# A change to a kernel

A Trainium2 kernel in raw Bass. Each change is traced through the code before it is run; then its result is given, and at the end why.

## The inputs

From the reference program:

~~~python
D_MODEL = 1024
BATCH = 1
SEQ = 128
DEPTH = 4
DEC_BATCH = 1
DEC_SEQ = 512
PAST_LEN = 256
GRID_W = 64
N_MIXERS = 3
N_POOL = (DEPTH + 2) // 3
N_HGRN = (DEPTH + 1) // 3
N_DIFF = DEPTH // 3
POOL_WINDOWS = (2, 4, 8, 16)
POOL_GROUP = D_MODEL // len(POOL_WINDOWS)
HGRN_EXPAND = 128
HGRN_HEADS = D_MODEL // HGRN_EXPAND
HGRN_DK = HGRN_EXPAND
HGRN_DV = D_MODEL // HGRN_HEADS
CHUNK = 32
DIFF_HEAD_DIM = 64
DIFF_HEADS = D_MODEL // (2 * DIFF_HEAD_DIM)
Q_BLOCK = 128
ROPE_BASE = 10000.0
D_FF = ((8 * D_MODEL // 3) + 127) // 128 * 128
CONV_W = 3
EPS = 1e-6
kernel_name = 'hybrid_diffusion_pool_hgrn2_diffattn_step'
F32 = jnp.float32
_drawn_inputs = setup_inputs
def setup_inputs(seed: int = 0) -> dict:
    key = jax.random.key(seed)
    ks = jax.random.split(key, 32)
    nrm = jax.random.normal
    d = D_MODEL
    return {
        'x_prompt': nrm(ks[0], (BATCH, SEQ, d), F32),
        'x_sample': nrm(ks[1], (DEC_BATCH, DEC_SEQ, d), F32),
        'state_hgrn': nrm(ks[2], (DEC_BATCH, N_HGRN, 2, HGRN_HEADS, HGRN_DK, HGRN_DV), F32),
        'cache_k': nrm(ks[3], (DEC_BATCH, N_DIFF, PAST_LEN, DIFF_HEADS, 2, DIFF_HEAD_DIM), F32),
        'cache_v': nrm(ks[4], (DEC_BATCH, N_DIFF, PAST_LEN, DIFF_HEADS, 2 * DIFF_HEAD_DIM), F32),
        'c': nrm(ks[5], (DEC_BATCH, d), F32),
        'c_ctx': nrm(ks[6], (d,), F32),
        'ada_w': nrm(ks[7], (DEPTH, d, 6 * d), F32) * (0.5 * d ** -0.5),
        'ada_b': nrm(ks[8], (DEPTH, 6 * d), F32) * 0.01,
        'norm1': 1.0 + 0.02 * nrm(ks[9], (DEPTH, d), F32),
        'norm2': 1.0 + 0.02 * nrm(ks[10], (DEPTH, d), F32),
        'final_norm': 1.0 + 0.02 * nrm(ks[11], (d,), F32),
        'pool_w': nrm(ks[12], (N_POOL, len(POOL_WINDOWS), POOL_GROUP, POOL_GROUP), F32) * POOL_GROUP ** -0.5,
        'pool_scale': 1.0 + 0.02 * nrm(ks[13], (N_POOL, d), F32),
        'hgrn_w_in': nrm(ks[14], (N_HGRN, d, 5 * d), F32) * d ** -0.5,
        'hgrn_lb': nrm(ks[15], (2, DEPTH, d), F32) * 0.5,
        'hgrn_norm': 1.0 + 0.02 * nrm(ks[16], (N_HGRN, HGRN_DV), F32),
        'hgrn_w_out': nrm(ks[17], (N_HGRN, d, d), F32) * d ** -0.5,
        'diff_w_in': nrm(ks[18], (N_DIFF, d, 3 * d), F32) * d ** -0.5,
        'diff_lambda': nrm(ks[19], (N_DIFF, 4, DIFF_HEAD_DIM), F32) * 0.1,
        'diff_subln': 1.0 + 0.02 * nrm(ks[20], (N_DIFF, 2 * DIFF_HEAD_DIM), F32),
        'diff_w_out': nrm(ks[21], (N_DIFF, d, d), F32) * d ** -0.5,
        'ffn_w_up': nrm(ks[22], (DEPTH, d, 2 * D_FF), F32) * d ** -0.5,
        'ffn_conv_w': nrm(ks[23], (DEPTH, CONV_W, CONV_W, 2 * D_FF), F32) * (1.0 / CONV_W),
        'ffn_conv_b': nrm(ks[24], (DEPTH, 2 * D_FF), F32) * 0.01,
        'ffn_w_down': nrm(ks[25], (DEPTH, D_FF, d), F32) * D_FF ** -0.5,
    }
def setup_inputs(seed=0):
    import zlib
    import numpy as np
    out = dict(_drawn_inputs(seed))
    spreads = {}
    factors = {'state_hgrn': 3.899,
     'norm2': 5.27,
     'final_norm': 7.848,
     'pool_scale': 6.048,
     'hgrn_norm': 33.468,
     'diff_lambda': 4.461,
     'diff_subln': 63.87,
     'ffn_conv_b': 8.0}
    for name, (base, spread) in spreads.items():
        noise = np.random.default_rng([zlib.crc32(name.encode()), seed]).standard_normal(out[name].shape)
        drawn = base * np.exp(spread * noise) if base else spread * noise
        out[name] = __import__('jax').numpy.asarray(drawn.astype(out[name].dtype))
    for name, factor in factors.items():
        out[name] = (out[name] * factor).astype(out[name].dtype)
    return out
~~~

## The kernel

This version passes the check below. Parts that the changes do not touch are left out, as marked.

~~~python
from contextlib import ExitStack
import math
import concourse.bass as bass
from concourse import mybir
F32 = mybir.dt.float32
F32R = mybir.dt.float32r
U32 = mybir.dt.uint32
ACT = mybir.ActivationFunctionType
ALU = mybir.AluOpType
AX = mybir.AxisListType
P = 128
D_MODEL = 1024
KT = D_MODEL // P
N_SAMPLE, N_PROMPT = 512, 128
T = N_SAMPLE + N_PROMPT
GRID_W = 64
ROWS = N_SAMPLE // GRID_W
DEPTH = 4
D_FF = ((8 * D_MODEL // 3) + 127) // 128 * 128
NPAIR = D_FF // P
HEADS = 8
LEVELS = 7
PAST = 256
EPS = 1e-6
KINDS = [i % 3 for i in range(DEPTH)]
CHUNKS_MOD = 48
RING_G = 10
SEGMENTS = [("up", 0, 10), ("down", 0, 8), ("up", 10, 8), ("down", 8, 4), ("up", 18, 2), ("up", 20, 2),
            ("down", 12, 6), ("down", 18, 4)]
RANGES = [(0, N_SAMPLE, 0), (N_SAMPLE, T, 1)]
BANK = 512
OUT = BANK - T // 2
HALVES = [(0, T // 2), (T // 2, T)]
SLOTS = 4
SCALE = 64 ** -0.5
MOD_AT = OUT + T
POOL_WINDOWS = (2, 4, 8, 16)
def tile_plan():
    plan = [("mod", 0, c, KT) for c in range(CHUNKS_MOD)]
    for layer, kind in enumerate(KINDS):
        mods = [("mod", layer + 1, c, KT) for c in range(CHUNKS_MOD)] if layer + 1 < DEPTH else []
        if kind == 1:
            for h in range(HEADS):
                plan += [("hgrn_in", layer, part * HEADS + h, KT) for part in (0, 3, 4, 1, 2)]
            plan += [("hgrn_out", layer, o, KT) for o in range(KT)]
        elif kind == 2:
            for h in range(HEADS):
                plan += [("diff_in", layer, part * HEADS + h, KT) for part in (0, 1, 2)]
            plan += [("diff_out", layer, o, KT) for o in range(KT)]
        for what, p0, n in SEGMENTS:
            if what == "up":
                for p in range(p0, p0 + n):
                    for index in (p, NPAIR + p):
                        plan += mods[:1] + [("up", layer, index, KT)]
                        mods = mods[1:]
            else:
                for o in range(KT):
                    if p0 + n == NPAIR and mods:
                        plan += mods[:1]
                        mods = mods[1:]
                    plan.append(("down", layer, (p0, n, o), n))
        assert not mods
    return plan
PLAN = tile_plan()
NTILES = len(PLAN)
NJOBS = sum(what != "mod" for what, *_ in PLAN)
def trunk(nc, dram):
    ctx = ExitStack()
    with ctx:
        def sb(name, shape, dt=F32):
            return ctx.enter_context(nc.sbuf_tensor(name, shape, dt))
        def sem(name):
            return ctx.enter_context(nc.semaphore(name))
# ... lines 74 to 79 left out
        w_lo = [sb(f"w_lo{j}", [P, KT * P], F32R) for j in range(SLOTS)]
        g_base = nc.sbuf_base
        g_hi = sb("g_hi", [P, RING_G, T], F32R)
        g_lo = sb("g_lo", [P, RING_G, T], F32R)
        sil_cond = sb("sil_cond", [P, KT * 2])
        cond = sb("cond", [P, KT, 4], F32R)
        mod = sb("mod", [P, 2, CHUNKS_MOD * 2])
        mod_b = sb("mod_b", [P, DEPTH, CHUNKS_MOD * 2])
        norms = sb("norms", [P, 2 * DEPTH + 1, KT * 2])
        mod_a = sb("mod_a", [P, KT * 2])
        norms_h = sb("norms_h", [P, 2])
        small = sb("small", [P, 32])
        ones_d = sb("ones_d", [P, P])
        ones_h = sb("ones_h", [P, P])
        ident = sb("ident", [P, P])
        unit = T * 4
        arena_base = nc.sbuf_base
        arena_size = 45 * 1024
        sb("arena", [P, arena_size // 4])
        U = T
        class Region:
            def __init__(self, name, spare=True):
                self.name, self.at, self.n = name, arena_base, 0
                self.spare = [g_base + 8 * unit, g_base + 9 * unit, g_base + 18 * unit, g_base + 19 * unit] if spare else []
            def __call__(self, what, elems, dt=F32):
                if self.spare and elems == U:
                    return nc.alloc_sbuf_tensor_at(f"{self.name}_{what}", [P, elems], dt, offset=self.spare.pop())
                a = nc.alloc_sbuf_tensor_at(f"{self.name}_{what}", [P, elems], dt, offset=self.at)
                self.at += elems * 4
                assert self.at <= arena_base + arena_size, (self.name, what, self.at - arena_base - arena_size)
                return a
        ffn = Region("ffn", spare=False)
        rstd = ffn("rstd", U)
        sq = [ffn("sq0", U), ffn("sq1", U)]
        hf = [ffn("hf0", U), ffn("hf1", U)]
        kept = ffn.at
        conv = ffn("conv", 2 * NPAIR * 10)
        acc_a, acc_v, sil = [[ffn(f"{what}{u}", U) for u in range(2)] for what in ("acc_a", "acc_v", "sil")]
        pool = Region("pool")
# ... lines 119 to 145 left out
        NK = N_SAMPLE + PAST
# ... lines 147 to 150 left out
        acc = [ctx.enter_context(nc.psum_tensor(f"acc{j}", [P, 1024], F32)) for j in range(SLOTS)]
# ... lines 152 to 155 left out
        hi_done, lo_done, job_done, job_used = sem("hi_done"), sem("lo_done"), sem("job_done"), sem("job_used")
# ... lines 157 to 162 left out
        mod_ready, mod_a_ready = sem("mod_ready"), sem("mod_a_ready")
# ... lines 164 to 180 left out
        y_ready, y_stored = sem("y_ready"), sem("y_stored")
        first, first_t, n = {}, {}, 0
        for t, (what, layer, index, nk) in enumerate(PLAN):
            if what != "mod":
                first.setdefault((what, layer), n)
                first_t.setdefault((what, layer), t)
                n += 1
        for layer in range(DEPTH):
            first_t["up", layer] -= layer + 1 < DEPTH
        POOL_LAYERS = [layer for layer in range(DEPTH) if KINDS[layer] == 0]
        pools = {layer: i for i, layer in enumerate(POOL_LAYERS)}
        mixer_loads, at = {}, 0
        for layer in range(DEPTH):
            at += 16 * (3, 2, 4)[KINDS[layer]]
            mixer_loads[layer] = at
        plain_norms = {2 * layer for layer in POOL_LAYERS}
        split_norms = [sum(1 for m in range(k) if m not in plain_norms) for k in range(2 * DEPTH + 2)]
        N_CONST = 6
        def x_updates(k):
            if k % 2 and KINDS[k // 2] == 0:
                return x_ready, KT * pools[k // 2]
            if k % 2:
                return job_used, first[("hgrn_out" if KINDS[k // 2] == 1 else "diff_out", k // 2)]
            layer = k // 2
            return job_used, first[("up", layer - 1)] + 2 * NPAIR + KT * (sum(what == "down" for what, *_ in SEGMENTS) - 1)
        wall, out_y = dram["wall"], dram["y"]
        def layer_parts():
            return [(layer, KINDS[layer]) for layer in range(DEPTH)]
        def segments(layer):
            n, t, k = first["up", layer], first_t["up", layer], (layer + 1) * CHUNKS_MOD
            for what, p0, count in SEGMENTS:
                mods = layer + 1 < DEPTH and (what == "up" or p0 + count == NPAIR)
                yield what, p0, count, n, t, mods, k
                jobs = 2 * count if what == "up" else KT
                n, t = n + jobs, t + jobs
                if mods:
                    t, k = t + (jobs if what == "up" else 4), k + jobs
        def loop(eng, iters, body):
            if iters == 1:
                body(0)
            else:
                with eng.Fori(0, iters) as i:
                    body(i)
        block = ctx.enter_context(nc.Block())
        @block.sync
        def _(sp):
# ... lines 227 to 229 left out
            sp.dma_start(mod_b[:], dram["ada_b"]).then_inc(bias_landed, 16)
            for dst, src in ((x[:], dram["x"]), (norms[:], dram["norms"]), (ones_d[:], dram["ones_d"]),
                             (ones_h[:], dram["ones_h"]), (ident[:], dram["ident"]), (norms_h[:], dram["norms_h"])):
                sp.dma_start(dst, src).then_inc(loaded, 16)
# ... lines 234 to 242 left out
        def _(pl):
            with pl.Fori(0, NTILES // SLOTS) as i:
                for j in range(SLOTS):
                    pl.wait_ge(hi_done, i * SLOTS + (j + 1))
                    nc.gpsimd.tensor_tensor(w_lo[j][:], w_raw[j][:], w_hi[j][:].bitcast(F32),
                                            ALU.subtract).then_inc(lo_done, 1)
        @block.tensor
        def _(pe):
            def product(out, terms, skip=False):
                for k, (a, b) in enumerate(terms):
                    mm = nc.tensor.matmul(out, a, b, start=(k == 0), stop=(k == len(terms) - 1), skip_group_check=skip)
                return mm
            def job(n, t, ps, j, nk, hi, lo, h_at=None):
                pe.wait_ge(lo_done, t + 1)
                if not (isinstance(n, int) and n < SLOTS):
                    pe.wait_ge(job_used, n - (SLOTS - 1))
                for c0, c1 in HALVES:
                    for k in range(nk):
# ... lines 261 to 265 left out
                        for u, (w, h) in enumerate(terms):
                            mm = nc.tensor.matmul(result[ps][:, c0:c1], w, h, start=(k == 0 and u == 0),
                                                  stop=(k == nk - 1 and u == 2))
                mm.then_inc(job_done, 1)
            def job_steps(n0, t0, a, b, depth, h_at=None):
                for step in range(a, b):
# ... lines 272 to 283 left out
                    if k == KT - 1:
                        mm.then_inc(job_done, 1)
            def mod_tile(t, j, ps, at=MOD_AT):
                pe.wait_ge(lo_done, t + 1)
                mm = product(acc[ps][:, at:at + 4], [(w[j][:, kt * P:(kt + 1) * P], cond[:, kt, :])
                                                             for kt in range(KT) for w in (w_hi, w_lo)])
                mm.then_inc(job_done, 1)
            def mod_tiles(i):
                for c in range(SLOTS):
                    if not (isinstance(i, int) and i == 0):
                        pe.wait_ge(mod_ready, i * SLOTS + (c - SLOTS + 1))
                    mod_tile(i * SLOTS + c, c, c)
            def norm(k, n_used):
                if n_used:
                    pe.wait_ge(job_used, n_used)
                for kt in range(KT):
                    pe.wait_ge(sq_done, KT * k + kt + 1)
                    for c0, c1 in HALVES:
                        mm = nc.tensor.matmul(result[0][:, c0:c1], ones_d[:], sq[kt % 2][:, c0:c1],
                                              start=(kt == 0), stop=(kt == KT - 1))
                    mm.then_inc(sq_used, 1)
            def head_norm(h0, ps):
                pe.wait_ge(osq_done, h0 + 1)
                for c0, c1, _ in RANGES:
                    mm = nc.tensor.matmul(ps[:, c0:c1], ones_h[:], sq[0][:, c0:c1], start=True, stop=True)
                mm.then_inc(oms_done, 1)
            def tokens(dst, src, tiles):
                for c in range(tiles):
                    mm = nc.tensor.transpose(dst[:, c * P:(c + 1) * P], src[:, c * P:(c + 1) * P], ident[:])
                return mm
            pe.wait_ge(silu_cond_done, 2)
            mod_tiles(0)
            with pe.Fori(1, CHUNKS_MOD // 8) as i:
                mod_tiles(i)
            pe.wait_ge(mod_ready, CHUNKS_MOD // 2)
            pe.wait_ge(loaded, 16 * N_CONST)
            hd = 0
            for layer, kind in layer_parts():
                n_used = first.get(("up", layer), 0) if kind == 0 else first[("hgrn_in" if kind == 1 else "diff_in", layer)]
                norm(2 * layer, n_used)
                if kind == 0:
                    pe.wait_ge(mixer_landed, mixer_loads[layer])
                    pe.wait_ge(sqrt_done, 2 * layer + 1)
                    for g in range(4):
                        if layer == 0 and g < 3:
                            for group in range(CHUNKS_MOD // 8 + 2 * g, CHUNKS_MOD // 8 + 2 * g + 2):
                                pe.wait_ge(mod_ready, SLOTS * group)
                                for c in range(SLOTS):
                                    mod_tile(SLOTS * group + c, c, 0, MOD_AT + 4 * c)
                        pe.wait_ge(pool_ready, KT * pools[layer] + 2 * g + 2)
                        for o in range(2):
                            u = 2 * g + o
                            j = 1 + u % 3
                            if u >= 3:
                                pe.wait_ge(x_ready, KT * pools[layer] + u - 2)
                            for c0, c1 in HALVES:
                                mm = product(result[j][:, c0:c1],
                                             [(pool_w[:, ((g * 2 + i) * 2 + o) * P:((g * 2 + i) * 2 + o + 1) * P],
                                               pool_d[:, 2 * g + i, c0:c1]) for i in range(2)])
                            mm.then_inc(pool_done, 1)
                elif kind == 1:
                    pe.wait_ge(mixer_landed, mixer_loads[layer])
                    n0, t0 = first[("hgrn_in", layer)], first_t[("hgrn_in", layer)]
                    job_steps(n0, t0, 0, 5 * KT, 2, KT * split_norms[2 * layer])
                    for h in range(HEADS):
                        def next_steps(point):
                            if h + 1 < HEADS:
                                job_steps(n0 + 5 * (h + 1), t0 + 5 * (h + 1), 4 * point, 4 * point + 4, 2)
# ... lines 352 to 355 left out
                        for level in range(LEVELS + 1):
# ... lines 357 to 365 left out
                            for c in range(5):
# ... lines 367 to 371 left out
                                def halves(t, half):
                                    return t[:, at].rearrange("p (b h m) -> p b h m", h=2, m=m)[:, :, half, :]
                                nc.tensor.matmul(halves(acc[s], 1), kf[:, at], halves(qf, 1), start=True, stop=True)
                                mm = nc.tensor.matmul(halves(acc[s], 0), kb[:, at], halves(qb, 0), start=True, stop=True)
# ... lines 376 to 409 left out
                    def scores_of(tile, kcache):
                        at = slice(tile * P, (tile + 1) * P)
                        for c in range(2):
                            rows = slice(64 * c, 64 * c + 64)
                            if tile < 4:
                                nc.tensor.matmul(acc[1 + c][:, 0:512], qr[rows, at], kr[rows, 0:512], start=True, stop=True)
                                mm = nc.tensor.matmul(acc[1 + c][:, 512:768], qr[rows, at], kcache[rows, :], start=True, stop=True)
                            else:
                                mm = nc.tensor.matmul(acc[1 + c][:, 0:P], qr[rows, at], kr[rows, at], start=True, stop=True)
                        mm.then_inc(sc_done, 1)
# ... lines 420 to 469 left out
                for what, p0, count, n, t, mods, k in segments(layer):
                    def body(i, what=what, p0=p0, count=count, n=n, t=t, mods=mods, begins=False):
                        per = 1 + mods
                        for j in range(SLOTS):
# ... lines 474 to 486 left out
                    if what == "up" and p0 == 0:
                        body(0, begins=True)
                        with pe.Fori(1, count // 2) as i:
                            body(i)
                    elif what == "up":
                        loop(pe, count // 2, body)
                    else:
                        pe.wait_ge(g_ready, g_at + p0 + count)
                        if mods:
                            body(0)
                            body(0, n=n + SLOTS, t=t + 2 * SLOTS, mods=False)
                        else:
                            loop(pe, 2, body)
            norm(2 * DEPTH, NJOBS)
        @block.scalar
        def _(act):
            steps = [0]
            def link(ins):
                ins.then_inc(act_step, 1)
                steps[0] += 1
                act.wait_ge(act_step, steps[0])
            def high(t, j):
                act.wait_ge(raw_landed[j], (t - j) * 4 + 16)
                if not (isinstance(t, int) and t < SLOTS):
                    act.wait_ge(job_done, t - (SLOTS - 1))
                nc.scalar.activation(w_hi[j][:], w_raw[j][:], ACT.Copy).then_inc(hi_done, 1)
            def ahead(t, j):
                if isinstance(t, int) and t + 3 >= NTILES:
                    return
                high(t + 3, (j + 3) % SLOTS)
            def ahead4(i, t):
                for j in range(SLOTS):
                    ahead(i * SLOTS + (t + j), j)
            def mixer_constants(layer):
                what = {0: ((inv, dram["inv"]), (pool_w, dram["pool_w"][pools.get(layer, 0)]),
                            (sg, dram["pool_scale"][pools.get(layer, 0)])),
                        1: ((masks, dram["masks"]), (lb_in, dram["lb"])),
                        2: ((cos, dram["cos"]), (sin, dram["sin"]), (turn, dram["turn"]), (lam_in, dram["lam"]))}[KINDS[layer]]
                for dst, src in what:
                    act.dma_start(dst[:], src).then_inc(mixer_landed, 16)
            def norm(k, plain):
                for kt in range(KT):
                    if k:
                        updated, before = x_updates(k)
                        act.wait_ge(updated, before + kt + 1)
                        if kt == 0:
                            act.wait_ge(h_full, KT * k)
                            if split_norms[k]:
                                act.wait_ge(h_ready, KT * split_norms[k])
                    if KT * k + kt >= 2:
                        act.wait_ge(sq_used, KT * k + kt - 1)
                    nc.scalar.activation(sq[kt % 2][:], x[:, kt, :], ACT.Square).then_inc(sq_done, 1)
                act.wait_ge(sq_used, KT * (k + 1))
                if k % 2 == 0 and k < 2 * DEPTH:
                    mixer_constants(k // 2)
                nc.scalar.activation(rstd[:], result[0], ACT.Sqrt, bias=EPS).then_inc(sqrt_done, 1)
                if k == 2 * DEPTH:
                    return
                layer, c0_b = k // 2, 24 * (k % 2)
                for kt in range(KT):
                    act.wait_ge(scaled, KT * k + kt + 1)
                    dst = pool_h[:, kt, :] if plain else h_hi[:, kt, :]
                    for c0, c1, row in RANGES:
                        b = 2 * (c0_b + kt) + row
                        ins = nc.scalar.activation(dst[:, c0:c1], sq[kt % 2][:, c0:c1], ACT.Identity,
                                                   bias=mod[:, layer % 2, b:b + 1])
                    ins.then_inc(h_full, 1)
            def head_norm(h0, src, ps, last, moved=False):
                act.wait_ge(*last)
                if h0:
                    act.wait_ge(o_ready, h0)
                nc.scalar.activation(sq[0][:], src[:, 0:T], ACT.Square).then_inc(osq_done, 1)
                if moved:
                    nc.scalar.activation(sq[1][:], src[:, 0:T], ACT.Copy).then_inc(o_moved, 1)
                act.wait_ge(oms_done, h0 + 1)
                nc.scalar.activation(rstd[:], ps[:, 0:T], ACT.Sqrt, bias=EPS).then_inc(osqrt_done, 1)
            def high_o(h0, h):
                act.wait_ge(o_full, h0 + 1)
                nc.scalar.activation(g_hi[:, h, :], sq[1][:], ACT.Copy).then_inc(o_rounded, 1)
            act.wait_ge(cond_landed, 16)
            nc.scalar.activation(sq[0][:, 0:2 * KT], sil_cond[:], ACT.Sigmoid).then_inc(act_step, 1)
            for j in range(3):
                high(j, j)
            act.wait_ge(silu_cond_done, 1)
            nc.scalar.activation(cond[:, :, 0:2], sil_cond[:].rearrange("p (k r) -> p k r", r=2), ACT.Copy).then_inc(act_step, 1)
            ahead4(0, 0)
            with act.Fori(1, CHUNKS_MOD // 8) as i:
                ahead4(i, 0)
            act.wait_ge(loaded, 16 * N_CONST)
            hd = 0
            for layer, kind in layer_parts():
                norm(2 * layer, kind == 0)
                if layer == 0:
                    with act.Fori(0, CHUNKS_MOD // 8) as i:
                        ahead4(i, CHUNKS_MOD // 2)
                if kind == 1:
                    n0, t0 = first[("hgrn_in", layer)], first_t[("hgrn_in", layer)]
                    act.wait_ge(lb_sem, 1)
                    nc.scalar.activation(lb_in[:], lb_in[:], ACT.Exp).then_inc(lb_sem, 1)
                    def project_head(h):
                        for part in range(5):
                            n, t = n0 + 5 * h + part, t0 + 5 * h + part
                            ahead(t, t % SLOTS)
                            if part in (1, 2, 4):
                                act.wait_ge(job_done, t + 1)
                                dst = {1: f_f, 2: f_b, 4: gates[h % 2]}[part]
                                if part == 1 and h:
                                    act.wait_ge(level_ready, (h - 1) * (LEVELS + 2) + 3)
                                nc.scalar.activation(dst[:], result[n % 2], ACT.Sigmoid).then_inc(sig_done, 1)
                    project_head(0)
                    for h in range(HEADS):
# ... lines 598 to 605 left out
                        hd += 1
                    t0 = first_t[("hgrn_out", layer)]
                    for o in range(KT):
                        ahead(t0 + o, (t0 + o) % SLOTS)
                elif kind == 2:
                    act.wait_ge(lam_sem, 1)
                    nc.scalar.activation(small[:, 2:4], small[:, 0:2], ACT.Exp).then_inc(lam_sem, 1)
                    n0, t0 = first[("diff_in", layer)], first_t[("diff_in", layer)]
                    qt = 0
                    for h in range(2):
# ... lines 616 to 619 left out
                    for h in range(HEADS):
# ... lines 621 to 624 left out
                        def exps(tile):
                            nk = NK if tile < 4 else P
                            act.wait_ge(mx_ready, 5 * h + tile + 1)
                            for c in range(2):
                                nc.scalar.activation(prob[c][:, 0:nk], acc[1 + c][:, 0:nk], ACT.Exp,
                                                     bias=small[:, 10 + c:11 + c], scale=SCALE,
                                                     accum_out=small[:, 12 + c:13 + c]).then_inc(exp_done, 1)
                        if h:
                            high_o(hd, h - 1)
# ... lines 634 to 658 left out
                for what, p0, count, n, t, mods, k in segments(layer):
                    per = 1 + mods
                    if what == "up":
                        def finish(d, side, slot):
                            if not (isinstance(d, int) and d < 2):
                                act.wait_ge(g_ready, d - 1)
                            nc.scalar.activation(sil[side][:], acc_a[side][:], ACT.Silu).then_inc(silu_done, 1)
                            act.wait_ge(gated, d + 1)
                            nc.scalar.activation(g_hi[:, slot, :], sil[side][:], ACT.Copy).then_inc(g_rounded, 1)
                        def body(i, fresh, n=n, t=t, p0=p0, per=per):
                            for pair in range(2):
                                p = i * 2 + (p0 + pair)
                                done = i * 2 + (g_at + p0 + pair)
                                for side in range(2):
                                    j = 2 * pair + side
                                    for u in range(per * j, per * j + per):
                                        tile = i * (SLOTS * per) + (t + u)
                                        ahead(tile, u % SLOTS)
                                    act.wait_ge(job_done, tile + 1)
                                    if not (isinstance(done, int) and done < 2):
                                        act.wait_ge(gated, done - 1)
# ... lines 680 to 692 left out
                        if layer == 0 and p0 == 0:
                            body(1, False)
                            start = 2
                        if count // 2 > start:
                            with act.Fori(start, count // 2) as i:
                                body(i, False)
                        if p0 != 18:
                            act.wait_ge(job_used, n + 2 * count - 1)
                            finish(g_at + p0 + count - 1, 1, (p0 + count - 1) % RING_G)
                    elif t + KT + 3 > NTILES:
                        for u in range(KT):
                            ahead(t + u, u % SLOTS)
                    else:
                        with act.Fori(0, 3 if mods else 2) as i:
                            ahead4(i, t)
            norm(2 * DEPTH, True)
            act.wait_ge(st_stored, 16 * HEADS)
            act.wait_ge(kv_stored, 32 * HEADS)
        @block.vector
        def _(dve):
            V = nc.vector
            steps = [0]
            def link(ins):
                ins.then_inc(dve_step, 1)
                steps[0] = steps[0] + 1
                dve.wait_ge(dve_step, steps[0])
            def linked_loop(iters, per, body, start=0):
                base = steps[0]
                if iters - start == 1:
                    body(start)
                    assert steps[0] == base + per
                    return
                with dve.Fori(start, iters) as i:
                    steps[0] = i * per + (base - start * per)
                    body(i)
                steps[0] = base + per * (iters - start)
            def mod_tile(k, ps, layer, at=MOD_AT):
                c = (k - layer * CHUNKS_MOD) * 2
                out = mod[:, layer % 2, bass.ds(c, 2)]
                link(V.tensor_tensor(out, acc[ps][:, at:at + 2], mod_b[:, layer, bass.ds(c, 2)], ALU.add))
                V.tensor_tensor(out, acc[ps][:, at + 2:at + 4], out, ALU.add).then_inc(mod_ready, 1)
            def norm(k, plain):
                layer = k // 2
                if k < 2 * DEPTH:
                    dve.wait_ge(mod_ready, (layer + 1) * CHUNKS_MOD if k else CHUNKS_MOD // 2)
                    s0 = 2 * (24 * (k % 2) + 8)
                    V.scalar_tensor_tensor(out=mod_a[:], in0=mod[:, layer % 2, s0:s0 + 2 * KT], scalar=1.0,
                                           in1=norms[:, k, :], op0=ALU.add, op1=ALU.mult).then_inc(mod_a_ready, 1)
                    dve.wait_ge(mod_a_ready, k + 1)
                dve.wait_ge(sqrt_done, k + 1)
                V.reciprocal(rstd[:], rstd[:]).then_inc(rstd_done, 1)
                dve.wait_ge(rstd_done, k + 1)
                for kt in range(KT):
                    if k == 2 * DEPTH:
                        V.scalar_tensor_tensor(out=pool_h[:, kt, :], in0=x[:, kt, :], scalar=norms[:, k, 2 * kt:2 * kt + 1],
                                               in1=rstd[:], op0=ALU.mult, op1=ALU.mult).then_inc(y_ready, 1)
                        continue
                    if kt >= 2 and plain:
                        dve.wait_ge(h_full, KT * k + kt - 1)
                    elif kt >= 2:
                        dve.wait_ge(h_ready, KT * split_norms[k] + kt - 1)
                    for c0, c1, row in RANGES:
                        ins = V.scalar_tensor_tensor(out=sq[kt % 2][:, c0:c1], in0=x[:, kt, c0:c1],
                                                     scalar=mod_a[:, 2 * kt + row:2 * kt + row + 1],
                                                     in1=rstd[:, c0:c1], op0=ALU.mult, op1=ALU.mult)
                    ins.then_inc(scaled, 1)
                    if not plain and kt >= 1:
                        low_h(k, kt - 1)
                if k < 2 * DEPTH and not plain:
                    low_h(k, KT - 1)
            def low_h(k, kt):
                dve.wait_ge(h_full, KT * k + kt + 1)
                layer, c0_b = k // 2, 24 * (k % 2)
                for c0, c1, row in RANGES:
                    b = 2 * (c0_b + kt) + row
                    ins = V.scalar_tensor_tensor(out=h_lo[:, kt, c0:c1], in0=sq[kt % 2][:, c0:c1],
                                                 scalar=mod[:, layer % 2, b:b + 1], in1=h_hi[:, kt, c0:c1].bitcast(F32),
                                                 op0=ALU.add, op1=ALU.subtract)
                ins.then_inc(h_ready, 1)
            def add_x(o, src, scalars, at):
                for c0, c1, row in RANGES:
                    ins = V.scalar_tensor_tensor(out=x[:, o, c0:c1], in0=src[:, c0:c1],
                                                 scalar=scalars[:, bass.ds(at + row, 1)],
                                                 in1=x[:, o, c0:c1], op0=ALU.mult, op1=ALU.add)
                return ins
            def project(n, t, layer):
                for o in range(KT):
                    dve.wait_ge(job_done, t + o + 1)
                    add_x(o, result[(n + o) % SLOTS], mod[:, layer % 2, :], 2 * (16 + o)).then_inc(job_used, 1)
            def head_norm(h0, src, gain, gated_by):
                dve.wait_ge(osqrt_done, h0 + 1)
                link(V.reciprocal(rstd[:], rstd[:]))
                link(V.tensor_tensor(sq[1][:], src[:, 0:T], rstd[:], ALU.mult))
                if gated_by is not None:
                    V.scalar_tensor_tensor(out=sq[1][:], in0=sq[1][:], scalar=gain, in1=gated_by[:],
                                           op0=ALU.mult, op1=ALU.mult).then_inc(o_full, 1)
                else:
                    V.tensor_scalar(sq[1][:], sq[1][:], gain, None, ALU.mult).then_inc(o_full, 1)
            def low_o(h0, h):
                dve.wait_ge(o_rounded, h0 + 1)
                V.tensor_tensor(g_lo[:, h, :], sq[1][:], g_hi[:, h, :].bitcast(F32), ALU.subtract).then_inc(o_ready, 1)
# ... lines 794 to 801 left out
                for l in range(DEPTH):
                    ins = V.tensor_tensor(by_layer[l], by_layer[l], top, ALU.subtract)
                ins.then_inc(lb_sem, 1)
                dve.wait_ge(lb_sem, 2)
                link(V.tensor_tensor(rest, by_layer[0], by_layer[1], ALU.add))
                for l in range(2, DEPTH):
                    link(V.tensor_tensor(rest, rest, by_layer[l], ALU.add))
                link(V.reciprocal(rest, rest))
                for l in range(2, layer + 1):
                    link(V.tensor_tensor(by_layer[1], by_layer[1], by_layer[l], ALU.add))
                link(V.tensor_tensor(top, by_layer[1], rest, ALU.mult))
                link(V.tensor_scalar(lb[:, 2 * KT:4 * KT], lb[:, 0:2 * KT], -1.0, 1.0, ALU.mult, ALU.add))
            link(V.memset(small[:], 0.0))
            dve.wait_ge(act_step, 1)
            V.tensor_tensor(sil_cond[:], sil_cond[:], sq[0][:, 0:2 * KT], ALU.mult).then_inc(silu_cond_done, 1)
            dve.wait_ge(act_step, 2)
            V.tensor_tensor(cond[:, :, 2:4], sil_cond[:].rearrange("p (k r) -> p k r", r=2), cond[:, :, 0:2].bitcast(F32),
                            ALU.subtract).then_inc(silu_cond_done, 1)
            def mod_tiles(i):
                for c in range(SLOTS):
                    dve.wait_ge(job_done, i * SLOTS + (c + 1))
                    mod_tile(i * SLOTS + c, c, 0)
            dve.wait_ge(bias_landed, 16)
            linked_loop(CHUNKS_MOD // 8, 4, mod_tiles)
            dve.wait_ge(loaded, 16 * N_CONST)
            hd = 0
            for layer, kind in layer_parts():
                norm(2 * layer, kind == 0)
                if kind == 0:
                    dve.wait_ge(mixer_landed, mixer_loads[layer])
                    link(V.tensor_tensor(sg[:], sg[:], mod[:, layer % 2, 32:48], ALU.mult))
                    for b in box_v:
                        link(V.memset(b[:], 0.0))
                    for kt in range(KT):
# ... lines 836 to 838 left out
                        H = [b[:].rearrange("p (r c) -> p r c", c=80) for b in box_h]
                        B = [b[:].rearrange("p (r c) -> p r c", c=GRID_W) for b in box_v]
# ... lines 841 to 874 left out
                        offs, src, s = (0, 160), 0, 1
                        lo_c, hi_c = 8 - w // 2, 136 - w // 2
                        while s < w:
                            end = hi_c + w - 2 * s
                            a, b = offs[src], offs[1 - src]
                            link(V.tensor_tensor(box_h[1][:, b + lo_c:b + end], box_h[1][:, a + lo_c:a + end],
                                                 box_h[1][:, a + lo_c + s:a + end + s], ALU.add))
                            src, s = 1 - src, 2 * s
                        a = offs[src]
                        link(V.tensor_tensor(box_m[:, N_SAMPLE:T], box_h[1][:, a + lo_c:a + hi_c],
                                             inv[:, g * T + N_SAMPLE:(g + 1) * T], ALU.mult))
                        V.tensor_tensor(pool_d[:, kt, :], box_m[:], pool_h[:, kt, :], ALU.subtract).then_inc(pool_ready, 1)
                        if layer == 0:
                            for group in {0: (0,), 1: (1,), 2: (2,), 3: (3,), 5: (4, 5)}.get(kt, ()):
                                group += CHUNKS_MOD // 8
                                dve.wait_ge(job_done, SLOTS * (group + 1))
                                for c in range(SLOTS):
                                    mod_tile(SLOTS * group + c, 0, 0, MOD_AT + 4 * c)
                        for u in {3: (0, 1), 5: (2, 3), 7: (4, 5, 6, 7)}.get(kt, ()):
                            dve.wait_ge(pool_done, KT * pools[layer] + u + 1)
                            add_x(u, result[1 + u % 3], sg, 2 * u).then_inc(x_ready, 1)
                elif kind == 1:
                    n0, t0 = first[("hgrn_in", layer)], first_t[("hgrn_in", layer)]
                    dve.wait_ge(mixer_landed, mixer_loads[layer])
                    lower_bounds(layer)
                    def take(h, part):
                        n, t = n0 + 5 * h + part, t0 + 5 * h + part
                        ps = result[n % 2]
                        if part == 0:
                            dve.wait_ge(job_done, t + 1)
                            if h:
                                dve.wait_ge(level_done, (h - 1) * (LEVELS + 1) + 1)
# ... lines 907 to 912 left out
                        elif part == 3:
                            dve.wait_ge(job_done, t + 1)
                            V.tensor_copy(v_t[:], ps).then_inc(job_used, 1)
                        else:
                            dve.wait_ge(sig_done, 3 * h + 3)
                            V.tensor_tensor(gates[h % 2][:], ps, gates[h % 2][:], ALU.mult).then_inc(job_used, 1)
                    def begin(h):
                        dve.wait_ge(job_used, n0 + 5 * (h + 1))
                        link(V.tensor_scalar(kf[:], f_f[:], -1.0, 1.0, ALU.mult, ALU.add))
                        link(V.tensor_scalar(kb[:], f_b[:], -1.0, 1.0, ALU.mult, ALU.add))
                        V.tensor_tensor(k_sum[:], kf[:], kb[:], ALU.add).then_inc(level_ready, 1)
                        if h:
                            dve.wait_ge(o_done, h)
                        link(V.tensor_tensor(qf[:], q[:], f_f[:], ALU.mult))
                        V.tensor_tensor(qb[:], q[:], f_b[:], ALU.mult).then_inc(level_ready, 1)
# ... lines 928 to 950 left out
                            def halves(t, half):
                                return t[:, 0:T].rearrange("p (b h m) -> p b h m", h=2, m=m)[:, :, half, :]
                            def total(t, half):
                                return t.rearrange("p (b h) -> p b h", h=2)[:, :, half:half + 1]
# ... lines 955 to 999 left out
                else:
# ... lines 1001 to 1003 left out
                    for u in range(2):
                        a = 128 * u
                        link(V.tensor_tensor(lam_in[:, a:a + 64], lam_in[:, a:a + 64], lam_in[:, a + 64:a + 128], ALU.mult))
                        link(V.tensor_reduce(small[:, u:u + 1], lam_in[:, a:a + 64], AX.X, ALU.add))
                    V.tensor_scalar(small[:, 7:8], small[:, 0:1], 1.0, None, ALU.mult).then_inc(lam_sem, 1)
                    dve.wait_ge(lam_sem, 2)
                    link(V.tensor_tensor(small[:, 4:5], small[:, 3:4], small[:, 2:3], ALU.subtract))
# ... lines 1011 to 1013 left out
                    def take(h, part):
                        dve.wait_ge(job_done, t0 + 3 * h + part + 1)
                        V.tensor_copy((dq, dk, dv_t)[part][:], result[0]).then_inc(job_used, 1)
                    def maxima(tile):
                        nk = NK if tile < 4 else P
                        dve.wait_ge(sc_done, 5 * h + tile + 1)
                        V.tensor_reduce(small[:, 8:9], acc[1][:, 0:nk], AX.X, ALU.max)
                        link(V.tensor_reduce(small[:, 9:10], acc[2][:, 0:nk], AX.X, ALU.max))
                        V.tensor_scalar(small[:, 10:12], small[:, 8:10], -SCALE, None, ALU.mult).then_inc(mx_ready, 1)
                    for part in range(3):
                        take(0, part)
# ... lines 1025 to 1071 left out
                for what, p0, count, n, t, mods, k in segments(layer):
                    if what == "up":
                        def gate(d, side, used):
                            dve.wait_ge(job_used, used)
                            dve.wait_ge(silu_done, d + 1)
                            V.tensor_tensor(sil[side][:], sil[side][:], acc_v[side][:], ALU.mult).then_inc(gated, 1)
                        def low_g(d, side, slot):
                            dve.wait_ge(g_rounded, d + 1)
                            V.tensor_tensor(g_lo[:, slot, :], sil[side][:], g_hi[:, slot, :].bitcast(F32),
                                            ALU.subtract).then_inc(g_ready, 1)
                        def body(i, fresh, n=n, p0=p0, mods=mods, k=k):
                            for pair in range(2):
                                p = i * 2 + (p0 + pair)
# ... lines 1085 to 1135 left out
                    else:
                        def body(i, n=n, t=t, mods=mods, k=k):
                            for j in range(SLOTS):
                                if mods:
                                    dve.wait_ge(job_done, t + 2 * j + 2)
                                    mod_tile(k + j, j, layer + 1)
                                else:
                                    dve.wait_ge(job_done, i * SLOTS + (t + j + 1))
                                for c0, c1, row in RANGES:
                                    ins = V.scalar_tensor_tensor(out=x[:, i * 4 + j, c0:c1], in0=result[j][:, c0:c1],
                                                                 scalar=mod[:, layer % 2, bass.ds(i * 8 + (2 * (40 + j) + row), 1)],
                                                                 in1=x[:, i * 4 + j, c0:c1], op0=ALU.mult, op1=ALU.add)
                                ins.then_inc(job_used, 1)
# ... lines 1149 to 1156 left out
def kernel(**inputs):
# ... lines 1158 to 1161 left out
    def chan(v):
        return np.moveaxis(v.reshape(*v.shape[:-1], -1, P), -1, 0)
    def tiles(w):
        k, n = w.shape
        return w.reshape(k // P, P, n // P, P).transpose(2, 1, 0, 3).reshape(n // P, P, -1)
    f32 = np.float32
    weights = {}
    for layer, kind in enumerate(KINDS):
# ... lines 1170 to 1175 left out
        weights["up", layer] = tiles(a["ffn_w_up"][layer])
        weights["down", layer] = tiles(a["ffn_w_down"][layer])
        weights["mod", layer] = tiles(a["ada_w"][layer])
    wall = np.zeros((NTILES, P, KT * P), f32)
    for n, (what, layer, index, nk) in enumerate(PLAN):
# ... lines 1181 to 1207 left out
    def sizes(n, w):
        i = np.arange(n)
        return np.clip(i + w // 2, 0, n) - np.clip(i - w // 2, 0, n)
# ... lines 1211 to 1239 left out
    dram = {k: nc.dram_tensor(f"in_{k}", v.shape, F32, kind="ExternalInput").ap() for k, v in data.items()}
    dram |= {k: nc.dram_tensor(f"out_{k}", v, F32, kind="ExternalOutput").ap() for k, v in outs.items()}
# ... lines 1242 to 1249 left out
~~~

## The check

Each version is built for the chip and then run in the instruction-level simulator with its race detector on. The run must end, and the outputs must be finite and agree with the reference within bounds. A version can fail by a data race, a semaphore race, a deadlock, NaN or inf, wrong values, a read of memory that it has not written, or a refusal by the build. The simulator fills memory that was never written with NaN and refuses most reads of bytes that still belong to an earlier tile.

## Change 1, to the kernel above

~~~diff
--- before.py
+++ after.py
@@ -35,10 +35,20 @@
 SCALE = 64 ** -0.5
 MOD_AT = OUT + T
 POOL_WINDOWS = (2, 4, 8, 16)
+def mods_in_ffn(layer):
+    if layer + 1 == DEPTH:
+        return 0
+    return CHUNKS_MOD if KINDS[layer + 1] else CHUNKS_MOD // 2
+def has_mods(layer, what, p0, n):
+    if mods_in_ffn(layer) == CHUNKS_MOD:
+        return what == "up" or (what, p0) == SEGMENTS[-1][:2]
+    return mods_in_ffn(layer) > 0 and (what, p0) in (SEGMENTS[0][:2], SEGMENTS[-1][:2])
 def tile_plan():
-    plan = [("mod", 0, c, KT) for c in range(CHUNKS_MOD)]
+    plan = [("mod", 0, c, KT) for c in range(CHUNKS_MOD // 2)]
     for layer, kind in enumerate(KINDS):
-        mods = [("mod", layer + 1, c, KT) for c in range(CHUNKS_MOD)] if layer + 1 < DEPTH else []
+        if kind == 0:
+            plan += [("mod", layer, c, KT) for c in range(CHUNKS_MOD // 2, CHUNKS_MOD)]
+        mods = [("mod", layer + 1, c, KT) for c in range(mods_in_ffn(layer))]
         if kind == 1:
             for h in range(HEADS):
                 plan += [("hgrn_in", layer, part * HEADS + h, KT) for part in (0, 3, 4, 1, 2)]
@@ -51,13 +61,13 @@
             if what == "up":
                 for p in range(p0, p0 + n):
                     for index in (p, NPAIR + p):
-                        plan += mods[:1] + [("up", layer, index, KT)]
-                        mods = mods[1:]
+                        if has_mods(layer, what, p0, n):
+                            plan.append(mods.pop(0))
+                        plan.append(("up", layer, index, KT))
             else:
                 for o in range(KT):
-                    if p0 + n == NPAIR and mods:
-                        plan += mods[:1]
-                        mods = mods[1:]
+                    if has_mods(layer, what, p0, n) and mods:
+                        plan.append(mods.pop(0))
                     plan.append(("down", layer, (p0, n, o), n))
         assert not mods
     return plan
@@ -89,6 +99,7 @@
         mod_a = sb("mod_a", [P, KT * 2])
         norms_h = sb("norms_h", [P, 2])
         small = sb("small", [P, 32])
+        warm = small[:, 20:32]
         ones_d = sb("ones_d", [P, P])
         ones_h = sb("ones_h", [P, P])
         ident = sb("ident", [P, P])
@@ -203,13 +214,15 @@
                 return job_used, first[("hgrn_out" if KINDS[k // 2] == 1 else "diff_out", k // 2)]
             layer = k // 2
             return job_used, first[("up", layer - 1)] + 2 * NPAIR + KT * (sum(what == "down" for what, *_ in SEGMENTS) - 1)
+        def late_mods(layer):
+            return first_t["up", layer] - CHUNKS_MOD // 2
         wall, out_y = dram["wall"], dram["y"]
         def layer_parts():
             return [(layer, KINDS[layer]) for layer in range(DEPTH)]
         def segments(layer):
             n, t, k = first["up", layer], first_t["up", layer], (layer + 1) * CHUNKS_MOD
             for what, p0, count in SEGMENTS:
-                mods = layer + 1 < DEPTH and (what == "up" or p0 + count == NPAIR)
+                mods = has_mods(layer, what, p0, count)
                 yield what, p0, count, n, t, mods, k
                 jobs = 2 * count if what == "up" else KT
                 n, t = n + jobs, t + jobs
@@ -325,11 +338,11 @@
                     pe.wait_ge(mixer_landed, mixer_loads[layer])
                     pe.wait_ge(sqrt_done, 2 * layer + 1)
                     for g in range(4):
-                        if layer == 0 and g < 3:
-                            for group in range(CHUNKS_MOD // 8 + 2 * g, CHUNKS_MOD // 8 + 2 * g + 2):
-                                pe.wait_ge(mod_ready, SLOTS * group)
+                        if g < 3:
+                            for group in (2 * g, 2 * g + 1):
+                                pe.wait_ge(mod_ready, layer * CHUNKS_MOD + CHUNKS_MOD // 2 + SLOTS * group)
                                 for c in range(SLOTS):
-                                    mod_tile(SLOTS * group + c, c, 0, MOD_AT + 4 * c)
+                                    mod_tile(late_mods(layer) + SLOTS * group + c, c, 0, MOD_AT + 4 * c)
                         pe.wait_ge(pool_ready, KT * pools[layer] + 2 * g + 2)
                         for o in range(2):
                             u = 2 * g + o
@@ -528,11 +541,12 @@
                 for kt in range(KT):
                     if k:
                         updated, before = x_updates(k)
-                        act.wait_ge(updated, before + kt + 1)
                         if kt == 0:
                             act.wait_ge(h_full, KT * k)
                             if split_norms[k]:
                                 act.wait_ge(h_ready, KT * split_norms[k])
+                            nc.scalar.activation(warm[:, k:k + 1], ones_d[:, 0:1], ACT.Sqrt)
+                        act.wait_ge(updated, before + kt + 1)
                     if KT * k + kt >= 2:
                         act.wait_ge(sq_used, KT * k + kt - 1)
                     nc.scalar.activation(sq[kt % 2][:], x[:, kt, :], ACT.Square).then_inc(sq_done, 1)
@@ -576,9 +590,9 @@
             hd = 0
             for layer, kind in layer_parts():
                 norm(2 * layer, kind == 0)
-                if layer == 0:
+                if kind == 0:
                     with act.Fori(0, CHUNKS_MOD // 8) as i:
-                        ahead4(i, CHUNKS_MOD // 2)
+                        ahead4(i, late_mods(layer))
                 if kind == 1:
                     n0, t0 = first[("hgrn_in", layer)], first_t[("hgrn_in", layer)]
                     act.wait_ge(lb_sem, 1)
@@ -734,7 +748,7 @@
             def norm(k, plain):
                 layer = k // 2
                 if k < 2 * DEPTH:
-                    dve.wait_ge(mod_ready, (layer + 1) * CHUNKS_MOD if k else CHUNKS_MOD // 2)
+                    dve.wait_ge(mod_ready, (layer + 1) * CHUNKS_MOD - (CHUNKS_MOD // 2 if plain else 0))
                     s0 = 2 * (24 * (k % 2) + 8)
                     V.scalar_tensor_tensor(out=mod_a[:], in0=mod[:, layer % 2, s0:s0 + 2 * KT], scalar=1.0,
                                            in1=norms[:, k, :], op0=ALU.add, op1=ALU.mult).then_inc(mod_a_ready, 1)
@@ -811,7 +825,7 @@
                     link(V.tensor_tensor(by_layer[1], by_layer[1], by_layer[l], ALU.add))
                 link(V.tensor_tensor(top, by_layer[1], rest, ALU.mult))
                 link(V.tensor_scalar(lb[:, 2 * KT:4 * KT], lb[:, 0:2 * KT], -1.0, 1.0, ALU.mult, ALU.add))
-            link(V.memset(small[:], 0.0))
+            link(V.memset(small[:, 0:20], 0.0))
             dve.wait_ge(act_step, 1)
             V.tensor_tensor(sil_cond[:], sil_cond[:], sq[0][:, 0:2 * KT], ALU.mult).then_inc(silu_cond_done, 1)
             dve.wait_ge(act_step, 2)
@@ -884,12 +898,10 @@
                         link(V.tensor_tensor(box_m[:, N_SAMPLE:T], box_h[1][:, a + lo_c:a + hi_c],
                                              inv[:, g * T + N_SAMPLE:(g + 1) * T], ALU.mult))
                         V.tensor_tensor(pool_d[:, kt, :], box_m[:], pool_h[:, kt, :], ALU.subtract).then_inc(pool_ready, 1)
-                        if layer == 0:
-                            for group in {0: (0,), 1: (1,), 2: (2,), 3: (3,), 5: (4, 5)}.get(kt, ()):
-                                group += CHUNKS_MOD // 8
-                                dve.wait_ge(job_done, SLOTS * (group + 1))
-                                for c in range(SLOTS):
-                                    mod_tile(SLOTS * group + c, 0, 0, MOD_AT + 4 * c)
+                        for group in {0: (0,), 1: (1,), 2: (2,), 3: (3,), 5: (4, 5)}.get(kt, ()):
+                            dve.wait_ge(job_done, late_mods(layer) + SLOTS * (group + 1))
+                            for c in range(SLOTS):
+                                mod_tile(layer * CHUNKS_MOD + CHUNKS_MOD // 2 + SLOTS * group + c, 0, layer, MOD_AT + 4 * c)
                         for u in {3: (0, 1), 5: (2, 3), 7: (4, 5, 6, 7)}.get(kt, ()):
                             dve.wait_ge(pool_done, KT * pools[layer] + u + 1)
                             add_x(u, result[1 + u % 3], sg, 2 * u).then_inc(x_ready, 1)
~~~

### Trace

1. The hunks in order.
 - `mods_in_ffn` and `has_mods` are new, and `tile_plan` is rewritten. A pool layer (0 and 3) takes mod chunks 24..47 inside its mixer, and layer 2's FFN carries only 24 chunks.
 - `warm = small[:, 20:32]` is a view of `small`.
 - `late_mods(layer)` is new, and `segments` takes `mods` from `has_mods`.
 - PE pool loop: mod tiles in every pool layer, into acc[0] at MOD_AT, waiting on `mod_ready`.
 - ACT `norm`: the `updated` wait moves down and a Sqrt into `warm` is added.
 - ACT: the `ahead4` loop runs for each pool layer.
 - DVE: the `norm` wait value changes, the memset is narrowed to `small[:, 0:20]`, and late mods run for each pool layer.

2. Does the plan keep the slot rule t % 4 == j? KINDS is [0,1,2,0].
 - Layer 0 has 24+24 mods, tiles 0..47. Its FFN has 44 up, 32 down and 48 mods, ending at 172.
 - Layer 1: 48 mixer tiles, 220; FFN 124, 344.
 - Layer 2: 32 mixer tiles, 376; FFN 76+24, 476.
 - Layer 3: 24 late mods, 500; FFN 76, 576.
 - NTILES is 576, divisible by 4, as with the old plan (48+124·3+48+32+76).
 - Layer 2's segments begin at 376, 416, 424, 440, 448, 452, 456 and 464, and end at 476. All are multiples of 4.
 - The 24 mods are 20 in ("up",0,10) and 4 in ("down",18,4). No pop meets an empty list, and `assert not mods` holds.

3. Does `late_mods` point at the right tiles? `first_t["up", layer] -= layer + 1 < DEPTH` subtracts one mod tile where the FFN opens with one. This holds for layers 0, 1 and 2, since `has_mods` is true for ("up",0) in each. Layer 0: the first up is tile 49, corrected to 48, less 24 gives 24. Layer 3: 500, no correction, less 24 gives 476. Both match the plan.

4. Do the k values in `segments` match `mod_ready`? Layer 2 starts at k = 144. After the first up, k = 164. The three later up segments have `mods` false and leave k alone. The last down uses 164..167. The count at the end of layer 2 is 168, and nothing skips or repeats.

5. PE in layer 3, by hand.
 - Group 0 waits `mod_ready` >= 144+24+0 = 168, which layer 2 supplies. It runs tiles 476..479 with j = 0..3.
 - Group 1 waits 172, group 3 waits 180, group 5 waits 188.
 - DVE after kt 0 waits `job_done` >= 480, reads four results and raises the count to 172. After kt 5 it waits 496 and 500, and ends at 192.
 - Could they block each other? For g = 1, PE needs groups 0, 1 and 2 consumed, which DVE does at kt 0, 1 and 2 without any pool product. At kt 3 DVE consumes group 3 first, then waits `pool_done` for u = 0,1. PE issued g = 0's products after group 1 and before groups 2 and 3, needing `pool_ready` for kt 1 only.
 - At kt 5, groups 4 and 5 precede u = 2,3. PE runs g = 1's products after group 3, then g = 2's groups: group 4 needs 184, given at kt 3, and group 5 needs 188, given inside kt 5. No cycle.

6. Is acc[0]'s bank free in layer 3? MOD_AT = 192+640 = 832, so columns 832..847 lie in acc[0]'s second bank, shared with result[0].
 - The rms sum there is read by ACT's Sqrt, and `pe.wait_ge(sqrt_done, 2 * layer + 1)` waits for 7.
 - Products in the mixer use result[1..3], which are other banks.
 - Each group waits for the previous group's DVE reads through `mod_ready`, so PE never writes while DVE reads.
 - By the Trainium skill's PSUM page a first matmul clears the bank's written bits but not data. Each mod tile is a complete group, so a later clear does no harm to finished columns.
 - The second norm's matmuls come after `pool_ready` of kt 7, behind the last `mod_ready` reads of kt 5 on DVE's queue. Those reads must complete, not merely issue: the linked add and semaphore waits of kt 6 and 7 and the PE chain `x_ready` follow them, and the skill describes VectorE's queue as strict FIFO. Also sq for that norm's first block reaches ACT only after `ahead4`, and the DVE steps between run for far longer than the read. Could ordering still be missing? Layer 0 issues this exact sequence, with the same links and increments, so layer 3 adds no new pair.

7. ACT's tile coverage. Layer 2's last down covers `ahead` 464..475, so highs up to 478. Layer 3's loop covers 476..499, highs 479..502, and the FFN then starts from 500. `high(t)` waits `job_done` >= t-3, so tile 479 needs 476 done count, which layer 2 already reached. Tile 502 needs 499, and the mod tiles themselves supply that. PE needs tile 499 at most before then. No wait points forward.

8. Mod values in layer 3. `c = (k - 144) * 2` with k from 168 gives columns 48..95 of mod[:, 1]. Its earlier contents belong to layer 1, finished. The mixer reads shift 0..15, scale 16..31 and gate 32:48, all in the first half. `norm(6)` on DVE waits 4·48-24 = 168. The FFN norm with `plain` false waits 192. Layer 0 gets 24 then 48, layers 1 and 2 get 96 and 144. The calls for odd k are left out; a false `plain` fits `split_norms`.

9. The moved ACT wait. `updated` still stands before each Square. `h_full` and `h_ready` concern the previous norm, whose increments do not depend on the later x update, so asking for them first cannot block anything new.

10. The added Sqrt. k runs 1..8, so it writes `small` columns 21..28, a different column each time. The input ones_d[:, 0:1] was landed before, by `act.wait_ge(loaded, 16 * N_CONST)`. It is an fp32 SBUF to SBUF ACTIVATE, legal, with a finite result. No printed line reads those columns. The memset now stops at column 20, so DVE and ACT share no bytes. Do any readers need zeros from column 20 on? Printed uses reach column 13; some attention lines are left out, and nothing printed suggests a higher column.

11. PE, ACT and DVE `body` lines for up segments are partly left out. Layer 2 now mixes segments with and without mods, but each takes `mods` and k per segment, and the two kinds occur already in layers 0 and 3.

12. No fault was found. The riskiest new access is PE's write into acc[0] columns 832..847 in layer 3, closed by the `sqrt_done` wait and `pe.wait_ge(mod_ready, layer * CHUNKS_MOD + CHUNKS_MOD // 2 + SLOTS * group)`. What remains is the hidden bodies and hidden columns of `small`. The forecast is that the version passes.

Verdict before the run: it passes the check (chance of passing: 87 in 100).

### Result

The version passed the check.

## Why change 1 passed

A near version failed with a data race:

~~~text
RaceCondition: Single-core race (core 0)
READ(w_lo0) without proper synchronization with prior op WRITE(w_lo0) which is Pool instruction #606, but this READ is only synchronized with Pool instructions through #604.
Prior Instruction I-197 :  PL TensorTensor wait:S[hi_done]>=R[Pool_tmp_194] out=[dt.float32r@w_lo0_set:[[1024, 128], [1, 1024]]] in=[dt.float32@w_raw0_set:[[1024, 128], [1, 1024]], dt.float32@w_hi0_set:[[1024, 128], [1, 1024]]] op=AluOpType.subtract  update:S[lo_done]++1
[cut]
~~~

From that version to this one:

~~~diff
--- before.py
+++ after.py
@@ -42,6 +42,6 @@
 def has_mods(layer, what, p0, n):
     if mods_in_ffn(layer) == CHUNKS_MOD:
-        return what == "up" or p0 + n == NPAIR
-    return mods_in_ffn(layer) > 0 and (p0 == 0 and what == "up" or p0 + n == NPAIR)
+        return what == "up" or (what, p0) == SEGMENTS[-1][:2]
+    return mods_in_ffn(layer) > 0 and (what, p0) in (SEGMENTS[0][:2], SEGMENTS[-1][:2])
 def tile_plan():
     plan = [("mod", 0, c, KT) for c in range(CHUNKS_MOD // 2)]
~~~

`has_mods` decides twice: `tile_plan` uses it to place mod tiles, and `segments` uses it to tell the engines where they stand. The two must count alike.

NPAIR is 22, so ("up", 20, 2) also satisfies the near version's `p0 + n == NPAIR`. Layers 0 and 1 are unaffected, since every "up" carries mods there. In layer 2, which carries 24, the plan put 20 in the first up and 4 in ("up", 20, 2). The list was then empty, and `and mods` quietly skipped the last down. `segments` had no such guard: it also gave that down mods, counting 28 against 24. Its last down ran 468 to 479, while the plan ended at 475 and `late_mods(3)` began at 476.

Tiles 476 to 479 were thus consumed twice, so `job_done` and `hi_done` ran four ahead of the tile numbers. `pe.wait_ge(lo_done, t + 1)` then no longer covered Pool's newest write of that slot. That is the message: a `w_lo0` read ordered through #604 but not #606. The printed part of the message does not name the reading instruction.

Here `(what, p0) in (SEGMENTS[0][:2], SEGMENTS[-1][:2])` selects exactly two segments, 20 + 4, and both walks end at 476. The rule comes from the code.

On a chip. No chip run of this version is shown, and a pass in the simulator leaves that open.

The trace in hindsight. Steps 2 and 4 decided it: the plan and `segments` both give layer 2 its mods as 20 and 4, ending at tile 476 and count 168. They did not single out ("up", 20, 2), whose end at 22 broke the near version, and step 12 called the acc[0] write the riskiest access instead.

Step 6 leans on layer 0 as precedent and on how long DVE steps take, neither of which is an ordering. Steps 8, 10 and 11 rest partly on left-out lines. The pass settles, for the check, the unseen up bodies and the narrowed memset of `small`.

To carry over. When one predicate both builds a tile plan and drives the engines' tile counters, evaluate it for every segment and check that a guard on one side, such as `and mods`, does not hide a count the other side still adds.
